# A change to a kernel

A Trainium2 kernel in raw Bass. Each change is traced through the code before it is run; then its result is given, and at the end why.

## The inputs

From the reference program:

~~~python
D_MODEL = 1024
BATCH = 1
SEQ = 512
DEPTH = 1
GRID_W = 64
CTX_LEN = 256
MIX_WIDTH = D_MODEL
HG_WIDTH = MIX_WIDTH // 2
HG_HEADS = 4
HG_KDIM = 128
HG_KEYS = HG_HEADS * HG_KDIM
HG_VDIM = HG_WIDTH // HG_HEADS
SC_WIDTH = MIX_WIDTH - HG_WIDTH
CONV_W = 3
CHUNK = 32
N_EXPERTS = 16
EC_CAPACITY = 2
EXPERT_DFF = 2 * D_MODEL
N_MOD = 6
EPS = 1e-6
IN_COLS = 3 * HG_KEYS + 2 * HG_WIDTH + 3 * SC_WIDTH
PLE_DIM = 256
NSA_HEADS = 8
NSA_GROUPS = 2
NSA_HPG = NSA_HEADS // NSA_GROUPS
HEAD_DIM = 64
CMP_LEN = 32
CMP_STRIDE = 16
CMP_HIDDEN = 256
SEL_LEN = 64
SEL_TOP = 16
WINDOW = 512
Q_BLOCK = 128
FORCE_SCORE = 1e4
CONV_CH = 512
CONV_WIDTH = 31
D_FF = 2816
FFN_CONV_WIDTH = 3
NEG = -1e30
NSA_Q = NSA_HEADS * HEAD_DIM
NSA_KV = 3 * 2 * NSA_GROUPS * HEAD_DIM
NSA_GATE = 3 * NSA_HEADS
CONV_IN = 2 * CONV_CH
MERGE = 2 * D_MODEL
N_IN = NSA_Q + NSA_KV + NSA_GATE + CONV_IN + MERGE
_drawn_inputs = setup_inputs
def setup_inputs(seed=0):
    out = dict(first_inputs(seed))
    for name, value in second_inputs(seed + 1).items():
        if name != "x":
            out[name + "_2"] = value
    return out
def setup_inputs(seed=0):
    import zlib
    import numpy as np
    out = dict(_drawn_inputs(seed))
    spreads = {}
    factors = {'ctx': 7.592,
     'c_ctx': 8.0,
     'norm_mix': 4.583,
     'norm_ffn': 7.118,
     'hg_norm': 8.0,
     'g_mix_2': 2.791,
     'cmp_pos_k_2': 24.063,
     'cmp_pos_v_2': 22.939,
     'conv_b_2': 4.027,
     'conv_ln_g_2': 2.899,
     'conv_ln_b_2': 8.0,
     'b_conv_out_2': 4.956,
     'ffn_conv_b_2': 4.112,
     'g_ple_2': 27.463}
    for name, (base, spread) in spreads.items():
        noise = np.random.default_rng([zlib.crc32(name.encode()), seed]).standard_normal(out[name].shape)
        drawn = base * np.exp(spread * noise) if base else spread * noise
        out[name] = jnp.asarray(drawn.astype(out[name].dtype))
    for name, factor in factors.items():
        out[name] = (out[name] * factor).astype(out[name].dtype)
    return out
~~~

## The kernel

This version passes the check below. Parts that the changes do not touch are left out, as marked.

~~~python
from contextlib import ExitStack
import concourse.bass as bass
from concourse import mybir
F32 = mybir.dt.float32
F32R = mybir.dt.float32r
I32 = mybir.dt.int32
ALU = mybir.AluOpType
ACT = mybir.ActivationFunctionType
AX = mybir.AxisListType
P = 128
T = 512
D = 1024
# ... lines 13 to 15 left out
DMA_SEMS = (*(f"g{i}" for i in range(6)), *(f"cg{i}" for i in range(4)), *(f"zf{i}" for i in range(4)), "x0", "x1", "rows0", "rows", "small", "ctx", "wple", *(f"scale{i}" for i in range(4)), *(f"shift{i}" for i in range(4)), "w0", "w1", "ptok", "gf", "out",
            *(f"m{i}" for i in range(9)), "mx", "my", "mz", "rows2", "mg0", "mg1", "mh0", "mh1", "mq0", "mq1")
SEMS = (
    "hi", "lo_v", "pe_gla",
    "pe_pre", "pe_ada", "pe_proj", "pe_scores", "pe_scan", "pe_inter", "pe_fill", "pe_mix", "pe_route", "pe_gather",
    "pe_half", "pe_up", "pe_down", "pe_comb", "pe_sq", "pe_z", "pe_cmp", "pe_att", "pe_val", "pe_mrg", "pe_ffn", "pe_ple", "pe_fin",
    "consts", "stage0", "cp0", "acc", "a_pre", "v_pre", "adatmp", "adaR", "adaT", "uh", "hx", "ul_v",
    "a_proj", "v_proj", "a_gla", "v_gla", "state", "a_fill", "v_fill", "g_y",
    "a_mix", "v_mix", "xt", "sq", "sqs", "wsq", "a_route", "v_route", "pe_back", "xt_back", "v_gather", "a_up", "v_up", "hT", "ys",
    "a_fin1", "v_fin1", "v_norm", "u2h", "u2l_v", "a_z", "v_z", "taps", "a_cmp", "v_cmp", "a_att", "v_att", "g_att",
    "turned_a", "turned_v", "oh", "ol", "a_mrg", "v_mrg", "a_ffn", "v_ffn", "gh", "gl_v",
# ... lines 27 to 33 left out
def build_program(nc, I, out):
    ctx = ExitStack()
    with ctx:
        s = {n: ctx.enter_context(nc.semaphore("s_" + n)) for n in DMA_SEMS + SEMS}
        at, bank_of, count = {}, {}, {}
        def up(ins, name, *key):
            ins.then_inc(s[name], 1)
            count[name] = at[(name, *key)] = at[name] = count.get(name, 0) + 1
# ... lines 42 to 58 left out
        def mem(n, at_=None):
            if at_ is None:
# ... lines 61 to 98 left out
        XT_AT = cursor[0]
# ... lines 100 to 103 left out
        XT = v3(own(8 * T, XT_AT), 8)
# ... lines 105 to 113 left out
        HF = XT
# ... lines 115 to 137 left out
        sums = mem(512, M + 4096)
        WRm = v3(mem(256, EARLY_AT), 8)
        wk = [mem(512, M + a_)[0:16, :] for a_ in (4608, 4096)]
        earlier = gainrow
# ... lines 142 to 183 left out
        last, ssq, red = small[:, 118:122], small[:, 122:138], small[:, 138:142]
# ... lines 185 to 188 left out
        U2H, U2L = v3(memR(4096, M), 8), v3(memR(4096, M + 4096), 8)
# ... lines 190 to 240 left out
        def lrows(name, src, n, tile):
            r0 = fill_at[tile]
            fill_at[tile] += n
            assert fill_at[tile] <= 128
            (rows1 if tile else rows0).append((stage[r0:r0 + n, tile, :], src))
            col[name] = PT[:, tile, r0:r0 + n]
# ... lines 247 to 278 left out
        def rows(w, r0, nk):
            def parts(slot):
                dst = slot[:, 0:nk * D].rearrange("p (k n) -> p k n", k=nk)
                return [(dst, w[r0:r0 + nk * P, :].rearrange("(k p) n -> p k n", p=P))]
            return parts
# ... lines 284 to 312 left out
        ZF, VI, ZB, QC, GC, GATEC, VC_, GATEB, WO = range(9)
        N1 = len(chunks)
        chunks += [(quartered(cols(win2, 1816, 512)), 4096, True), (cols(win2, 1304, 512), 4096, True),
# ... lines 316 to 319 left out
                   (rows(I["w_conv_out_2"][0], 0, 4), 4096, True), (cols(I["w_out_2"][0], 0, 512), 4096, True),
                   (cols(I["w_out_2"][0], 512, 512), 4096, True)]
        CG, CV, KV, KVG, Q2, CK1, WO2, GA1, GB1, CO2, WO3 = (N1 + i for i in (0, 1, 2, 3, 4, 5, 7, 8, 10, 12, 13))
# ... lines 323 to 326 left out
        PG = len(chunks)
# ... lines 328 to 342 left out
        def quarter(c, i):
            step = chunks[c][1] // 4
            return slice(step * i, step * i + step)
        def a_divide(a, c, pieces=range(4)):
            for i in pieces:
# ... lines 348 to 352 left out
                if (c, i) == (CG, 0):
                    up(a.activation(high_part(c)[:, 0:512], whole(c)[:, 0:512], ACT.Copy), "hi", c, "first")
                    z = slice(512, 1024)
# ... lines 356 to 378 left out
        def sync(sp):
# ... lines 380 to 396 left out
            for dst, src in rows1:
                sp.dma_start(dst, src).then_inc(s["rows"], 16)
# ... lines 399 to 440 left out
            for n in (0, 1, 2, 5, 7, 15, 3, 4, 6, 8, 22, *range(9, 15), *range(16, 22), *range(23, NBLK)):
# ... lines 442 to 465 left out
                if n in HALVED:
                    for half, z in enumerate((slice(0, 2048), slice(2048, 4096))):
# ... lines 468 to 481 left out
                if BEFORE[n] is not None:
# ... lines 483 to 520 left out
        def moe_used(n):
            if n == "ple":
                return ("pe_ple", "e", 7)
            p, r = divmod(n // 2, 12)
            return ("pe_down", p, r - 8) if r >= 8 else ("pe_up", p, r // 4, r % 4)
        def freed(c):
            fixed = {ZF: ("pe_proj", "cgate", 0, 1), VI: ("pe_proj", "vctx", 1), ZB: ("pe_proj", "sigb", 3),
                     QC: ("pe_proj", "q", 3), GC: ("pe_proj", "gtok", 3), GATEC: ("pe_fill", "c", 3),
                     VC_: ("pe_fill", "v", 3), GATEB: ("pe_fill", "b", 3), WO: ("pe_mix", "res", 3),
                     WO + 1: ("pe_mix", "res", 7), CG: ("pe_z", "cg"), CV: ("pe_z", "ci", 3), KV: ("pe_z", "ct", 0),
                     KVG: ("pe_z", "ct", 2), Q2: ("pe_z", "q2", 3), CK1: ("pe_cmp", "rows"), CK1 + 1: ("pe_cmp", "rows"),
                     WO2: ("pe_mrg", "ya", 7), GA1: ("pe_mrg", "ga", 3), GA1 + 1: ("pe_mrg", "ga", 7),
                     CO2: ("pe_mrg", "yb", 7), GB1: ("pe_mrg", "gb", 3), GB1 + 1: ("pe_mrg", "gb", 7),
                     WO3: ("pe_mrg", "wo", 3), WO3 + 1: ("pe_mrg", "wo", 7),
                     PG: ("pe_ple", "pg", 3, 0), PG + 1: ("pe_ple", "pg", 3, 1)}
            if c in fixed:
                return fixed[c]
            if c < DN:
                return ("pe_ffn", "fv", 2 * (c - UP) + 1)
            h, i = divmod(c - DN, 3)
            return ("pe_ffn", "dn", h, KD[i][0] + KD[i][1] - 1)
        def tensor(pe):
            turn = {"order": list(range(8)), "i": 0}
            free, ready = {}, set()
            def after(b):
                if b in free:
                    pe.wait_ge(s[free[b][0]], val(*free[b]))
            def take(key, *reader):
                b = turn["order"][turn["i"] % len(turn["order"])]
                turn["i"] += 1
                after(b)
                free[b], bank_of[key] = reader, b
                return banks[b]
            def claim(b, key, *reader):
                after(b)
                free[b], bank_of[key] = reader, b
                return banks[b]
            def hold(key, *reader):
                o = take(key, *reader)
                i_ = turn["i"] % len(turn["order"])
                turn["order"] = [x_ for x_ in turn["order"][i_:] + turn["order"][:i_] if x_ != bank_of[key]]
                turn["i"] = 0
                return o
            def let_go(key):
                i_ = turn["i"] % len(turn["order"])
                turn["order"] = turn["order"][i_:] + turn["order"][:i_] + [bank_of[key]]
                turn["i"] = 0
            def weights(c, k, nk):
                q = ((k + 1) * 4 - 1) // nk
                for i in (q - 1, q):
                    if i >= 0 and (c, i) not in ready:
                        ready.add((c, i))
                        pe.wait_ge(s["lo_v"], val("lo_v", c, i))
            def three(o, wh, wl, xh, xl, first, last):
                pe.matmul(o, wh, xh, start=first, stop=False)
                pe.matmul(o, wl, xh, start=False, stop=False)
                return pe.matmul(o, wh, xl, start=False, stop=last)
            def three_of_four(os_, ws, xs, first, last):
                (wh, wl), (xh, xl) = ws, xs
                for o, w in zip(os_, wh):
                    pe.matmul(o, w, xh, start=first, stop=False)
                for o, w in zip(os_, wl):
                    pe.matmul(o, w, xh, start=False, stop=False)
                for o, w in zip(os_, wh):
                    ins = pe.matmul(o, w, xl, start=False, stop=last)
                return ins
            def tiles(c, nk):
                n = chunks[c][1] // nk
                return (z[:, 0:nk * n].rearrange("p (k n) -> p k n", k=nk) for z in (high_part(c), low_part(c)))
            def turn_blocks(o, blocks):
                for n, b in enumerate(blocks):
                    k, m = b.shape[0], b.shape[1]
                    ins = pe.transpose(o[:, m * n:m * n + m] if k == P else o[:, k * n:k * n + k], b, ident[0:k, 0:k])
                return ins
            def project(o, c, j, xh, xl, nk=8, m=128, ks=None):
                wh, wl = tiles(c, nk)
                z = slice(128 * j, 128 * j + m)
                for k in ks or range(nk):
                    weights(c, k, nk)
                    ins = three(o, wh[:, k, z], wl[:, k, z], xh[:, k, :], xl[:, k, :], k == 0, k == nk - 1)
                return ins
            def project_tokens(o, c, t, xh, xl):
                wh, wl = tiles(c, 8)
                z = slice(128 * t, 128 * t + 128)
                for k in range(8):
                    weights(c, k, 8)
                    ins = three(o[:, 0:512], xh[:, k, z], xl[:, k, z], wh[:, k, :], wl[:, k, :], k == 0, k == 7)
                return ins
            def run_in(n):
                for _ in range(n):
                    pe.matmul(banks[7][:, 0:256], ident, ones256, start=True, stop=True)
            pe.wait_ge(s["consts"], val("consts", "ones256"))
            run_in(8)
            pe.wait_ge(s["v_pre"], val("v_pre", "identR"))
            for _ in range(16):
                pe.transpose(banks[7][:, 0:128].bitcast(F32R), identR, identR)
            pe.wait_ge(s["rows0"], 16 * len(rows0))
            o = take(("pt",), "v_pre", "pt")
            up(pe.transpose(o[:, 0:128], stage[:, 0, :], ident), "pe_pre", "pt")
            run_in(3)
            def ada_columns(q, a, *bs):
                key = ("ada", q)
                if a == SCALE:
                    claim(bs[0], key, "adatmp", q) if bs else take(key, "adatmp", q)
                o = banks[bank_of[key]]
                pe.wait_ge(s["a_pre"], val("a_pre", "cp"))
                pe.wait_ge(s[f"scale{q}" if a == SCALE else f"shift{q}"], 16)
                z = slice(256 * a, 256 * a + 256)
                for k in range(8):
                    ins = pe.matmul(o[32 * (k % 4):32 * (k % 4) + 32, z], CP[:, k, :], early[q][:, a, k, :],
                                    start=k < 4, stop=k >= 4)
                if a == SHIFT:
                    up(ins, "pe_ada", q)
            def ada_turned(q, *bs):
                o = claim(bs[0], ("adaT", q), "adaT", q) if bs else take(("adaT", q), "adaT", q)
                pe.wait_ge(s["adatmp"], val("adatmp", q))
                pe.wait_ge(s["consts"], val("consts", "sel"))
                t = adatmp[q % 2]
# ... lines 639 to 641 left out
            def tokens_turned(t):
                pe.wait_ge(s["v_pre"], val("v_pre", "xn", t))
                for half in range(2):
                    o = take(("xt", t, half), "v_pre" if half else "a_pre", "xt", t, half)
                    up(turn_blocks(o, [xn[:, t, 512 * half + 128 * j:512 * half + 128 * j + 128] for j in range(4)]),
                       "pe_pre", "xt", t, half)
# ... lines 648 to 658 left out
            def ctx_gate(c, d):
                wh, wl = tiles(c, 8)
                for h2 in range(2):
                    o = take(("cg", d, h2), "a_proj", "cg", d, h2)
                    pe.wait_ge(s["v_proj"], val("v_proj", "hc"))
                    for hh in range(2):
                        z = slice(256 * h2 + 128 * hh, 256 * h2 + 128 * hh + 128)
                        for k in range(8):
                            weights(c, k, 8)
                            ins = three(o[:, 256 * hh:256 * hh + 256], wh[:, k, z], wl[:, k, z], HCH[:, k, :],
# ... lines 669 to 684 left out
            os_ = [take(("sig", h), "a_proj", "sig", h) for h in range(4)]
            wh, wl = tiles(ZF, 8)
            for k in range(8):
# ... lines 688 to 690 left out
                weights(ZF, k, 8)
                pe.wait_ge(s["uh"], val("uh", k))
                pe.wait_ge(s["ul_v"], val("ul_v", k))
                for j in range(4):
# ... lines 695 to 697 left out
                    z = slice(128 * j, 128 * j + 128)
                    ins = three(os_[j][:, :], wh[:, k, z], wl[:, k, z], UH[:, k, :], UL[:, k, :], k == 0, k == 7)
# ... lines 700 to 708 left out
            for t in range(4):
                o = take(("vtok", t), "a_proj", "vtok", t)
                up(project_tokens(o, VI, t, UH, UL), "pe_proj", "vtok", t)
                if t == 0:
                    pe.wait_ge(s["rows"], 16 * len(rows1))
# ... lines 714 to 724 left out
            for h in range(4):
                o = take(("sigb", h), "a_proj", "sigb", h)
                up(project(o[:, :], ZB, h, UH, UL), "pe_proj", "sigb", h)
            ctx_turned(1)
            for h in range(4):
                o = take(("q", h), "a_proj", "q", h)
                up(project(o[:, :], QC, h, UH, UL), "pe_proj", "q", h)
# ... lines 732 to 736 left out
            def ada_rows():
                pe.wait_ge(s["consts"], val("consts", "ones256"))
                pe.wait_ge(s["acc"], val("acc", 31))
                for b in range(2):
# ... lines 741 to 744 left out
                    up(ins, "pe_ada", "rows", b)
# ... lines 746 to 754 left out
            def conv(which, j):
                c, reader = VC_, ("v_fill", "u", j)
                o = take(("cv", which, j), *reader)
                up(project(o[:, :], c, j, UH, UL), "pe_fill", which, j)
            def conv_between(which, j):
                claim(6, ("cv", which, j), *(("v_fill", "yb", j) if which == "b" else ("a_fill", "c", j)))
                up(project(banks[6][:, :], GATEB if which == "b" else GATEC, j, UH, UL), "pe_fill", which, j)
            def gla(d):
                K = gK[d]
                def scored(t):
                    o = take(("sc", d, t), "v_gla", "sc", d, t)
                    for h in range(4):
                        for c in range(2):
                            z = slice(128 * t + 64 * c, 128 * t + 64 * c + 64)
# ... lines 769 to 780 left out
                for t in range(4):
# ... lines 782 to 785 left out
                    for h in range(4):
                        for c in range(2):
                            pp = slice(64 * c, 64 * c + 64)
# ... lines 789 to 794 left out
                def scan_products(q):
                    os_ = [(i, take(("kv", d, i), "state", d, i)) for i in (2 * q, 2 * q + 1) if i < 7]
# ... lines 797 to 799 left out
                    for h in range(4):
                        for i, o in os_:
                            t, c = divmod(7 - i if d else i, 2)
                            pp = slice(64 * c, 64 * c + 64)
# ... lines 804 to 835 left out
            def wout(c, os_, js, ks, first, last_, *ready_key):
                wh, wl = tiles(c, 8)
                for k in ks:
                    weights(c, k, 8)
# ... lines 840 to 843 left out
                    for o, j in zip(os_, js):
                        z = slice(128 * j, 128 * j + 128)
                        ins = three(o[:, :], wh[:, k, z], wl[:, k, z], mixh[k], mixl[k], k == first, k == last_)
# ... lines 847 to 851 left out
            res = [take(("res", j), "xt", "res", j) for j in range(4)]
# ... lines 853 to 877 left out
            def route_sums(d0):
                pe.wait_ge(s["v_route"], val("v_route", "wrm"))
                for d in (d0, d0 + 1):
                    g = 64 * (d % 2)
                    pe.wait_ge(s["sq"], val("sq", 1, d, 0))
                    pe.matmul(st1[g:g + 32, :], WRm[:, d, :], XT[:, d, :], start=d < 2, stop=d > 5)
# ... lines 884 to 892 left out
            for j in range(4):
                o = take(("res", 4 + j), "xt", "res", 4 + j)
# ... lines 895 to 905 left out
            def token_rows(t, half, js=range(4)):
# ... lines 907 to 909 left out
                for j in js:
                    ins = pe.transpose(o[:, 128 * j:128 * j + 128], XT[:, 4 * half + j, 128 * t:128 * t + 128], ident)
# ... lines 912 to 948 left out
            def gather(p, k):
                i = p % 2
                o = take(("xs", p, k), "v_gather", "xs", p, k)[:, 0:128]
                pe.wait_ge(s["v_gather"], val("v_gather", "sp", p, *(() if p else ("first",))))
# ... lines 953 to 964 left out
            def combine(p, d):
                o = take(("cb", p, d), "xt", "moe", p, d)
                if p == 7 and d > 3:
                    pe.wait_ge(s["v_fin1"], val("v_fin1", "ys"))
                else:
                    pe.wait_ge(s["ys"], val("ys", p, 1 if p < 7 else 0 if d else "first"))
# ... lines 971 to 987 left out
            def expert_up(p, kind, k, *between):
                ws = [landed_block(24 * p + 8 * kind + 2 * k + e) for e in range(2)]
                for r in range(2):
                    pe.wait_ge(s["v_gather"], val("v_gather", "xs", p, 2 * k + r))
                    for fc in range(4):
# ... lines 993 to 998 left out
                        if kind == 1 and k == 3 and r == 1 and fc < 3:
                            up(ins, "pe_up", p, "last", fc)
# ... lines 1001 to 1006 left out
                if kind == 1 and k == 3:
                    at["pe_up", p, "last", 3] = at["pe_up", p, kind, k]
# ... lines 1009 to 1103 left out
            def four(c, os_, gen, xh, xl, between=()):
                wh, wl = tiles(c, 8)
                for k in range(8):
                    weights(c, k, 8)
                    if gen:
                        u2_ready(gen, k)
                    else:
                        pe.wait_ge(s["v_mrg"], val("v_mrg", "ml", k))
                    zs = [slice(128 * j, 128 * j + 128) for j in range(4)]
                    ins = three_of_four([o[:, :] for o in os_], ([wh[:, k, z] for z in zs], [wl[:, k, z] for z in zs]),
                                        (xh[:, k, :], xl[:, k, :]), k == 0, k == 7)
# ... lines 1115 to 1121 left out
            wh, wl = tiles(CG, 8)
            cols4 = [slice(128 * j, 128 * j + 128) for j in range(4)]
            for k in range(8):
                pe.wait_ge(s["hi"], val("hi", CG, k // 2 if k else "first"))
                pe.wait_ge(s["u2h"], val("u2h", 1, k))
                for j, z in enumerate(cols4):
                    pe.matmul(cg[j][:, :], wh[:, k, z], U2H[:, k, :], start=k == 0, stop=False)
                pe.wait_ge(s["lo_v"], val("lo_v", CG, k // 2 if k else "first"))
                for j, z in enumerate(cols4):
                    pe.matmul(cg[j][:, :], wl[:, k, z], U2H[:, k, :], start=False, stop=False)
                pe.wait_ge(s["u2l_v"], val("u2l_v", 1, k))
                for j, z in enumerate(cols4):
                    ins = pe.matmul(cg[j][:, :], wh[:, k, z], U2L[:, k, :], start=False, stop=k == 7)
# ... lines 1135 to 1138 left out
            for j in range(4):
# ... lines 1140 to 1151 left out
                up(project(o[:, :], CV, j, U2H, U2L), "pe_z", "ci", j)
            def columns(c, c0, m, i):
                o = take(("ct", i), "a_z", "ct", i)
                wh, wl = tiles(c, 8)
                for k in range(8):
                    weights(c, k, 8)
                    ins = three(o[0:m, :], wh[:, k, c0:c0 + m], wl[:, k, c0:c0 + m], U2H[:, k, :], U2L[:, k, :], k == 0, k == 7)
                up(ins, "pe_z", "ct", i)
            def gate_columns():
                o = take(("ct", 2), "a_z", "ct", 2)
                pe.wait_ge(s["v_z"], val("v_z", "wg"))
                for r in range(2):
                    for g in range(4):
                        ins = pe.matmul(o[32 * g:32 * g + 32, :], WG[:, 2 * g + r, :], XT[:, 2 * g + r, :],
                                        start=r == 0, stop=r == 1)
                up(ins, "pe_z", "ct", 2)
            def to_tokens(i, m):
                o = take(("tk", i), "v_z", "tk", i)
                pe.wait_ge(s["a_z"], val("a_z", "ct", i))
                for t in range(4):
                    z = slice(128 * t, 128 * t + 128)
# ... lines 1173 to 1177 left out
            def scores(un, n):
                i, br = un // 2, un % 2
                ts_ = ([0, 1], [2], [3])[n]
                os_ = [take(("s", un, g, n), "v_att", "s", un, g, ts_[-1]) for g in range(2)]
                for t in ts_:
                    c = 128 * (t == 1)
                    for g in range(2):
                        gp = slice(64 * g, 64 * g + 64)
                        ins = pe.matmul(os_[g][:, c:c + 128 * (t + 1)], q2[gp, i, 128 * t:128 * t + 128],
                                        KR[gp, br, 0:128 * (t + 1)], start=True, stop=True)
                up(ins, "pe_att", "s", un, n)
            for w_ in range(2):
                o = take(("kcat", w_), "v_z", "kcr", w_)
                up(project(o[:, :], KV, w_, U2H, U2L), "pe_z", "kcat", w_)
            o = take(("kz", 0), "v_z", "kz", 0)
            up(project(o[:, :], KV, 2, U2H, U2L), "pe_z", "kz", 0)
            columns(KV, 384, 128, 0)
            o = take(("kz", 1), "v_z", "kz", 1)
            up(project(o[:, :], KVG, 0, U2H, U2L), "pe_z", "kz", 1)
# ... lines 1197 to 1199 left out
            for i in range(4):
                o = take(("q2", i), "a_z", "q2", i)
                up(project(o[:, :], Q2, i, U2H, U2L), "pe_z", "q2", i)
# ... lines 1203 to 1212 left out
            def hidden_rows():
                o = claim(0, ("cm",), "a_cmp", "rows")
# ... lines 1215 to 1220 left out
                up(ins, "pe_cmp", "rows")
            def hidden_turned():
                o = claim(1, ("cmT",), "a_cmp", "hid")
                pe.wait_ge(s["a_cmp"], val("a_cmp", "rows"))
# ... lines 1225 to 1296 left out
                    scores(un + 3, 0)
                if un:
                    values(un - 1)
                if un == 4:
                    compressed_values(0)
                turned(un, 1)
                if un == 0:
                    second_layer()
                if un == 3:
                    compressed_turned()
                if un < 5:
                    scores(un + 3, 1)
                    scores(un + 3, 2)
            values(7)
            turn["order"], turn["i"] = list(range(8)), 0
            for d in range(8):
                wh, wl = tiles(WO2, 4)
                o = take(("ya", d), "a_mrg", "ya", d)
                z = slice(128 * d, 128 * d + 128)
                for i in range(4):
                    weights(WO2, i, 4)
                    pe.wait_ge(s["ol"], val("ol", i))
                    ins = three(o[:, :], wh[:, i, z], wl[:, i, z], OH[:, i, :], OL[:, i, :], i == 0, i == 3)
                up(ins, "pe_mrg", "ya", d)
            for d in range(8):
                c, j = GA1 + d // 4, d % 4
                o = take(("ga", d), "a_mrg", "ga", d)
                if d == 0:
                    for k in range(8):
                        u2_ready(2, k)
                up(project(o[:, :], c, j, U2H, U2L), "pe_mrg", "ga", d)
            for d in range(8):
                o = take(("gb", d), "a_mrg", "gb", d)
                up(project(o[:, :], GB1 + d // 4, d % 4, U2H, U2L), "pe_mrg", "gb", d)
                if d == 2:
                    o = take(("mu",), "v_mrg", "xc", 3)
                    pe.wait_ge(s["v_mrg"], val("v_mrg", "mean", 3))
                    up(pe.matmul(o[:, :], onesC, csq[:, 0, :], start=True, stop=True), "pe_mrg", "mu")
                if d == 4:
                    o = take(("var",), "a_mrg", "var")
                    pe.wait_ge(s["v_mrg"], val("v_mrg", "vs", 3))
                    up(pe.matmul(o[:, :], onesC, csq[:, 0, :], start=True, stop=True), "pe_mrg", "var")
            for d in range(8):
                wh, wl = tiles(CO2, 4)
                o = take(("yb", d), "v_mrg", "gy", d)
                z = slice(128 * d, 128 * d + 128)
                pe.wait_ge(s["v_mrg"], val("v_mrg", "cl"))
                for i in range(4):
                    weights(CO2, i, 4)
                    ins = three(o[:, :], wh[:, i, z], wl[:, i, z], CH[:, i, :], CL[:, i, :], i == 0, i == 3)
                up(ins, "pe_mrg", "yb", d)
            up(four(WO3, [take(("wo", d), "xt", "wo", d) for d in range(4)], 0, U2H, U2L), "pe_mrg", "wo", 3)
            for j in range(4):
                o = take(("wo", 4 + j), "xt", "wo", 4 + j)
                up(project(o[:, :], WO3 + 1, j, U2H, U2L), "pe_mrg", "wo", 4 + j)
            os_ = [take(("fg" if j < 2 else "fv", j % 2), "v_ffn", "sfg" if j < 2 else "sfv", j % 2) for j in range(4)]
            up(four(UP, os_, 3, V2H, V2L, ((square_sum, 3, "a_ffn", "ln"),)), "pe_ffn", "fv", 1)
            for c in range(1, 11):
                for j in range(2):
                    t = 2 * c + j
                    for n, part in enumerate(("fg", "fv")):
                        o = take((part, t), "v_ffn", "s" + part, t)
                        up(project(o[:, :], UP + c, 2 * n + j, V2H, V2L), "pe_ffn", part, t)
            def residual_turned(t, h):
                key, reader = ("ht", t, h), ("v_ple" if h else "a_ple", "ht", t, h)
                o = take(key, *reader) if h else claim(bank_of["dn", t], key, *reader)
                pe.wait_ge(s["xt"], val("xt", "dn", 4 * h + 3))
                up(turn_blocks(o, [XT[:, 4 * h + j, 128 * t:128 * t + 128] for j in range(4)]), "pe_ple", "ht", t, h)
            for h in range(2):
                os_ = [take(("dn", 4 * h + j), "xt", "dn", 4 * h + j) for j in range(4)]
                for i, (k0, nk) in enumerate(KD):
                    c = DN + 3 * h + i
                    wh, wl = tiles(c, nk)
                    for k in range(nk):
                        kk = k0 + k
                        n = 22 * h + kk
                        xh, xl = gh[n % 4]
                        weights(c, k, nk)
                        pe.wait_ge(s["gl_v"], val("gl_v", n))
                        zs = [slice(128 * j, 128 * j + 128) for j in range(4)]
                        ins = three_of_four([o[:, :] for o in os_], ([wh[:, k, z] for z in zs], [wl[:, k, z] for z in zs]),
                                            (xh, xl), kk == 0, kk == 21)
                        up(ins, "pe_ffn", "dn", h, kk)
                        if h and kk in (6, 9, 12, 15):
                            residual_turned(kk // 3 - 2, 0)
            wh, wl = tiles(PG, 8)
            gates = [take(("pg", t, 0), "a_ple", "pg", t, 0) for t in range(4)]
            for k in range(8):
                weights(PG, k, 8)
                u2_ready(4, k)
                for t in range(4):
                    z = slice(128 * t, 128 * t + 128)
                    ins = three(gates[t][:, :], V2H[:, k, z], V2L[:, k, z], wh[:, k, :], wl[:, k, :], k == 0, k == 7)
                    if k == 7:
                        up(ins, "pe_ple", "pg", t, 0)
                if k == 5:
                    o = take(("st", 4), "a_ple", "ln")
                    pe.wait_ge(s["sqs"], val("sqs", 4, 7))
                    for t in range(4):
                        ins = pe.matmul(o[:, 2 * t:2 * t + 2], sum4[:, 128 * t:128 * t + 128], onesD[:, 0:2], start=True, stop=True)
                    up(ins, "pe_sq", 4, 7, 0)
            for t in range(4):
                residual_turned(t, 1)
                o = take(("pg", t, 1), "a_ple", "pg", t, 1)
                up(project_tokens(o, PG + 1, t, V2H, V2L), "pe_ple", "pg", t, 1)
        def scalar(a):
            def bank(*key):
                return banks[bank_of[key]] if key in bank_of else banks[0]
# ... lines 1405 to 1412 left out
            def square(g, d, ready_key, which=0, gain=1.0):
                bufs = (sq1, sq2, sq3, sq4)[g - 1]
                k = len(done[g])
                a.wait_ge(s["xt"], val("xt", *ready_key))
# ... lines 1417 to 1419 left out
                up(a.activation(bufs[k % 2], XT[:, d, :], ACT.Square, scale=gain), "sq", g, d, which)
# ... lines 1421 to 1439 left out
            for t in range(4):
                a.wait_ge(s["pe_pre"], val("pe_pre", "xt", t, 0))
                up(copy(XT[:, 0:4, 128 * t:128 * t + 128], v3(bank("xt", t, 0)[:, :], 4)), "a_pre", "xt", t, 0)
# ... lines 1443 to 1446 left out
            def context_root():
                a.wait_ge(s["ctx"], 16)
                a.wait_ge(s["pe_pre"], val("pe_pre", "xt", 3, 1))
# ... lines 1450 to 1469 left out
            def ctx_gate(d):
# ... lines 1471 to 1481 left out
                a.wait_ge(s["v_proj"], val("v_proj", "last", d))
                for h in range(4):
                    up(a.activation(cB[:, h, :], cB[:, h, :], ACT.Exp, scale=-1.0, bias=last[:, h:h + 1]),
# ... lines 1485 to 1544 left out
            for b in range(2):
                a.wait_ge(s["pe_ada"], val("pe_ada", "rows", b))
# ... lines 1547 to 1576 left out
            for t in range(4):
                z = slice(128 * t, 128 * t + 128)
                a.wait_ge(s["pe_mix"], val("pe_mix", "o", t))
                up(copy(MH[:, :, z], v3(bank("mix", t)[:, :], 4)), "a_mix", "mh", t)
            for t in range(4):
                for half in range(2):
                    a.wait_ge(s["pe_mix"], val("pe_mix", "xr", t, half))
                    up(copy(XT[:, 4 * half:4 * half + 4, 128 * t:128 * t + 128], v3(bank("xr", t, half)[:, :], 4)),
# ... lines 1585 to 1603 left out
            for p in range(8):
# ... lines 1605 to 1614 left out
                for fc in range(5):
# ... lines 1616 to 1618 left out
                    if p == 1 and fc:
                        for j in (2 * fc - 2, 2 * fc - 1):
                            a.wait_ge(s["pe_back"], val("pe_back", j))
                            up(copy(XT[:, j, :], bank("back", j)[:, :]), "xt_back", j)
# ... lines 1623 to 1630 left out
                if p == 7:
                    up(copy(ys[:, 0:128], bank("y", p, 0)[:, 0:128]), "ys", p, "first")
# ... lines 1633 to 1639 left out
            for d in range(8):
                a.wait_ge(s["xt"], val("xt", "moe", 7, d))
                a.wait_ge(s["v_fin1"], val("v_fin1", "gain"))
                up(a.activation(U2H[:, d, :], XT[:, d, :], ACT.Copy, scale=gain12[:, d:d + 1]), "u2h", 1, d)
# ... lines 1644 to 1652 left out
            def normed(gen, d):
                a.wait_ge(s["v_norm"], val("v_norm", gen, d))
                up(copy(U2H[:, d, :], FTS[gen][d % 2]), "u2h", gen, d)
# ... lines 1656 to 1712 left out
            a.wait_ge(s["pe_cmp"], val("pe_cmp", "rows"))
            up(a.activation(hrow, bank("cm")[:, 0:256], ACT.Gelu_apprx_tanh), "a_cmp", "rows")
# ... lines 1715 to 1740 left out
            for d in range(8):
                a.wait_ge(s["pe_mrg"], val("pe_mrg", "ya", d))
# ... lines 1743 to 1745 left out
            for d in range(8):
                a.wait_ge(s["pe_mrg"], val("pe_mrg", "ga", d))
                if d > 1:
                    a.wait_ge(s["v_mrg"], val("v_mrg", "ga", d - 2))
# ... lines 1750 to 1752 left out
            for d in range(8):
                a.wait_ge(s["pe_mrg"], val("pe_mrg", "gb", d))
# ... lines 1755 to 1757 left out
                if d == 3:
                    for j in range(4):
                        a.wait_ge(s["v_mrg"], val("v_mrg", "xc", j))
                        up(a.activation(csq[:, j, :], CO[:, j, :], ACT.Square), "a_mrg", "csq", j)
                if d == 4:
                    a.wait_ge(s["pe_mrg"], val("pe_mrg", "var"))
# ... lines 1764 to 1767 left out
                    for j in range(4):
                        a.wait_ge(s["v_mrg"], val("v_mrg", "xn", j))
# ... lines 1770 to 1773 left out
            for d in range(8):
                a.wait_ge(s["v_mrg"], val("v_mrg", "gm", d))
                up(copy(U2H[:, d, :], YAo[:, d, :]), "a_mrg", "m", d)
                if d < 4:
                    a_divide(a, WO3, [d])
            a_divide(a, WO3 + 1)
            def gained(gen, d, gain, name):
                a.wait_ge(s["xt"], val("xt", name, d))
                up(a.activation(V2H[:, d, :], XT[:, d, :], ACT.Copy, scale=gain[:, d:d + 1]), "u2h", gen, d)
            for d in range(8):
                gained(3, d, col["g_ffn"], "wo")
                square(3, d, ("wo", d))
# ... lines 1786 to 1837 left out
            def gate_of(t, h):
                a.wait_ge(s["pe_ple"], val("pe_ple", "pg", t, h))
                if h:
                    a.wait_ge(s["xt"], val("xt", "pg", t, 0))
                up(a.activation(gate[t], bank("pg", t, h)[:, :], ACT.Sigmoid, scale=rtok4[:, t:t + 1]), "a_ple", "pg", t, h)
            def squares(t, h):
                a.wait_ge(s["xt"], val("xt", "pg", t, h))
# ... lines 1845 to 1869 left out
        def vector(v):
            def bank(*key):
                return banks[bank_of[key]] if key in bank_of else banks[0]
            def own_wait(name):
                v.wait_ge(s[name], max(1, so_far(name)))
# ... lines 1875 to 1896 left out
            def ada_bias(q):
                v.wait_ge(s["pe_ada"], val("pe_ada", "T", q))
                v.wait_ge(s["v_pre"], val("v_pre", "pt"))
                z = slice(2 * q, 2 * q + 2)
# ... lines 1901 to 1904 left out
            for t in range(4):
                v.wait_ge(s["pe_pre"], val("pe_pre", "xt", t, 1))
                up(v.tensor_copy(XT[:, 4:8, 128 * t:128 * t + 128], v3(bank("xt", t, 1)[:, :], 4)), "v_pre", "xt", t, 1)
            def modulation(q):
                z = slice(2 * q, 2 * q + 2)
# ... lines 1910 to 1936 left out
            for q in range(4):
                ada_bias(q)
                modulation(q)
                if q == 0:
                    v.wait_ge(s["a_pre"], val("a_pre", "xt", 3, 0))
# ... lines 1942 to 1958 left out
            def ctx_gate(d):
# ... lines 1960 to 1966 left out
                up(v.tensor_copy(last, cB[:, :, 0 if d else 255]), "v_proj", "last", d)
# ... lines 1968 to 2002 left out
            def gates(d):
# ... lines 2004 to 2013 left out
                first = gB.rearrange("p h (n j c) -> p (h n) j c", j=2, c=32)[:, :, d, :]
                ended = ends.rearrange("p h (n j) -> p (h n) j", j=2)[:, :, d].unsqueeze(2).to_broadcast([P, 32, 32])
                up(v.tensor_tensor(first, first, ended, ALU.subtract), "v_gla", "k", d)
# ... lines 2017 to 2073 left out
            def cleared(d):
                v.wait_ge(*((s["pe_gla"], val("pe_gla", "o", 0, 3)) if d else (s["pe_ada"], val("pe_ada", "rows", 1))))
# ... lines 2076 to 2149 left out
            for t in range(4):
                z = slice(128 * t, 128 * t + 128)
# ... lines 2152 to 2164 left out
            for d in range(8):
# ... lines 2166 to 2170 left out
                if d == 5:
                    v.wait_ge(s["pe_route"], val("pe_route", "mp"))
                    for h in range(2):
                        z = slice(64 * h, 64 * h + 64)
# ... lines 2175 to 2178 left out
                up(v.scalar_tensor_tensor(out=XT[:, d, :], in0=bank("res", d)[:, :], scalar=adaT[:, 16 + d, 0:1],
                                          in1=XT[:, d, :], op0=ALU.mult, op1=ALU.add), "xt", "res", d)
# ... lines 2181 to 2216 left out
            def gather_masks(p):
# ... lines 2218 to 2228 left out
                else:
                    up(v.tensor_tensor(s4[:, 0:2], io[:, 0:2], sl[:, 0:2], ALU.is_equal), "v_gather", "sp", p, "first")
# ... lines 2231 to 2250 left out
            def combine(p, ds):
                for d in ds:
# ... lines 2253 to 2255 left out
                    up(v.scalar_tensor_tensor(out=XT[:, d, :], in0=bank("cb", p, d)[:, :], scalar=adaT[:, 40 + d, 0:1],
                                              in1=XT[:, d, :], op0=ALU.mult, op1=ALU.add), "xt", "moe", p, d)
# ... lines 2258 to 2265 left out
            for p in range(8):
# ... lines 2267 to 2284 left out
                for fc in range(4):
                    v.wait_ge(s["pe_up"], val("pe_up", p, "last", fc))
                    v.wait_ge(s["a_up"], val("a_up", p, fc))
                    o = ab[:, 512 * fc:512 * fc + 512].rearrange("a (k p) -> a p k", k=4)
                    up(v.tensor_tensor(o, bank("up", p, 1, fc).rearrange("a (p k) -> a p k", k=4),
                                       stm[:, fc, :].rearrange("a (p k) -> a p k", k=4), ALU.mult), "v_up", p, fc)
# ... lines 2291 to 2313 left out
            def projected_rest(d):
                v.wait_ge(s["u2h"], val("u2h", 1, d))
                v.wait_ge(s["xt"], val("xt", "moe", 7, d))
                up(v.scalar_tensor_tensor(out=U2L[:, d, :], in0=XT[:, d, :], scalar=gain12[:, d:d + 1],
                                          in1=U2H[:, d, :].bitcast(F32), op0=ALU.mult, op1=ALU.subtract), "u2l_v", 1, d)
# ... lines 2319 to 2322 left out
            first_rest("first", slice(0, 512))
            combine(7, [1])
            projected_rest(0)
            first_rest(0, slice(512, 1024))
# ... lines 2327 to 2334 left out
            def normed(gen, d, gain, r_):
# ... lines 2336 to 2338 left out
                up(v.scalar_tensor_tensor(out=f, in0=XT[:, d, :], scalar=gain[:, d:d + 1], in1=r_, op0=ALU.mult, op1=ALU.mult),
                   "v_norm", gen, d)
            def normed_rest(gen, d):
                v.wait_ge(s["u2h"], val("u2h", gen, d))
                up(v.tensor_tensor(U2L[:, d, :], FTS[gen][d % 2], U2H[:, d, :].bitcast(F32), ALU.subtract), "u2l_v", gen, d)
# ... lines 2344 to 2437 left out
            def weights(un, g):
                su, ri = st[un % 4][:, 8:16], st[un % 4][:, 16:24]
                v.wait_ge(s["a_att"], val("a_att", "s", un, g, 3))
                up(v.reciprocal(ri[:, 4 * g:4 * g + 4], su[:, 4 * g:4 * g + 4]), "v_att", "ri", un, g)
# ... lines 2442 to 2477 left out
            for un in range(3):
# ... lines 2479 to 2481 left out
                if un:
                    weights(un - 1, 0)
                    weights(un - 1, 1)
# ... lines 2485 to 2487 left out
            for un in range(8):
# ... lines 2489 to 2493 left out
                if un < 6:
                    weights(un + 2, 0)
# ... lines 2496 to 2521 left out
                if un < 6:
                    weights(un + 2, 1)
# ... lines 2524 to 2536 left out
            v_divide(v, GA1)
            conv_taps(13)
            for d in range(8):
                v.wait_ge(s["a_mrg"], val("a_mrg", "ga", d))
                up(v.tensor_tensor(YAo[:, d, :], YAo[:, d, :], ytmp[d % 2], ALU.mult), "v_mrg", "ga", d)
                if d in (1, 5):
                    v_divide(v, GA1 + 1 if d == 1 else GB1)
                conv_taps((3, 3, 4, 7, 7, 3, 4, 0)[d])
            conv_taps(124 - tap[0])
            v.wait_ge(s["taps"], val("taps", 3, 30))
            for j in range(1, 4):
                up(v.tensor_tensor(csq[:, 0, :], CO[:, 0, :] if j == 1 else csq[:, 0, :], CO[:, j, :], ALU.add), "v_mrg", "mean", j)
                own_wait("v_mrg")
            v_divide(v, GB1 + 1)
            v.wait_ge(s["pe_mrg"], val("pe_mrg", "mu"))
            for j in range(4):
                up(v.tensor_tensor(CO[:, j, :], CO[:, j, :], bank("mu")[:, :], ALU.subtract), "v_mrg", "xc", j)
            for j in range(1, 4):
                v.wait_ge(s["a_mrg"], val("a_mrg", "csq", j))
                if j > 1:
                    own_wait("v_mrg")
                up(v.tensor_tensor(csq[:, 0, :], csq[:, 0, :], csq[:, j, :], ALU.add), "v_mrg", "vs", j)
            v.wait_ge(s["a_fin1"], val("a_fin1", "r1"))
            for d in range(8):
                up(v.scalar_tensor_tensor(out=XT[:, d, :], in0=XT[:, d, :], scalar=col["norm_final"][:, d:d + 1], in1=r1,
                                          op0=ALU.mult, op1=ALU.mult), "v_z", "x2", d)
            v.wait_ge(s["a_mrg"], val("a_mrg", "rs2"))
            for j in range(4):
                up(v.tensor_tensor(CO[:, j, :], CO[:, j, :], rs2, ALU.mult), "v_mrg", "xn", j)
            v_divide(v, CO2)
            v.wait_ge(s["a_mrg"], val("a_mrg", "ch"))
            up(v.tensor_tensor(CL, CO, CH.bitcast(F32), ALU.subtract), "v_mrg", "cl")
            def merged_rest(d):
                v.wait_ge(s["a_mrg"], val("a_mrg", "m", d))
                up(v.tensor_tensor(U2L[:, d, :], YAo[:, d, :], U2H[:, d, :].bitcast(F32), ALU.subtract), "v_mrg", "ml", d)
            for d in range(8):
                v.wait_ge(s["pe_mrg"], val("pe_mrg", "yb", d))
                up(v.scalar_tensor_tensor(out=YB[d], in0=bank("yb", d)[:, :], scalar=col["b_co"][:, d:d + 1], in1=YB[d],
                                          op0=ALU.add, op1=ALU.mult), "v_mrg", "gy", d)
                own_wait("v_mrg")
                up(v.tensor_tensor(YAo[:, d, :], YAo[:, d, :], YB[d], ALU.add), "v_mrg", "gm", d)
                if d:
                    merged_rest(d - 1)
                if d in (1, 2, 3, 4):
                    v_divide(v, WO3, [d - 1])
            merged_rest(7)
            v_divide(v, WO3 + 1)
            def gained(gen, d, gain):
                v.wait_ge(s["u2h"], val("u2h", gen, d))
                up(v.scalar_tensor_tensor(out=V2L[:, d, :], in0=XT[:, d, :], scalar=gain[:, d:d + 1],
                                          in1=V2H[:, d, :].bitcast(F32), op0=ALU.mult, op1=ALU.subtract), "u2l_v", gen, d)
            for d in range(8):
                v.wait_ge(s["pe_mrg"], val("pe_mrg", "wo", max(3, d)))
                up(v.tensor_tensor(XT[:, d, :], bank("wo", d)[:, :], XT[:, d, :], ALU.add), "xt", "wo", d)
                if d == 3:
                    for d_ in range(4):
                        gained(3, d_, col["g_ffn"])
                        if d_:
                            add_squares(3, d_)
                if d == 4:
                    v_divide(v, UP, [0, 1])
                    gained(3, 4, col["g_ffn"])
                    v_divide(v, UP, [2, 3])
                if d > 4:
                    gained(3, d, col["g_ffn"])
                if d > 3:
                    add_squares(3, d)
            v_divide(v, UP + 1)
            v.wait_ge(s["a_ffn"], val("a_ffn", "rstd"))
            def token_scaled(part, t):
                v.wait_ge(s["pe_ffn"], val("pe_ffn", *(("fv", 1) if t < 2 else (part, t))))
                if t:
                    v.wait_ge(s["v_ffn"], val("v_ffn", part, t - 1))
                up(v.tensor_tensor(scaled_up[part], bank(part, t)[:, :], rstd3, ALU.mult), "v_ffn", "s" + part, t)
            def outer_taps(part, o, t, n):
                w0, w1_ = col["fcw01"][:, n:n + 1], col["fcw01"][:, 44 + n:45 + n]
                b = scaled_up[part]
                v.wait_ge(s["a_ffn"], val("a_ffn", part, t))
                up(v.scalar_tensor_tensor(out=o[:, 1:], in0=b[:, 0:T - 1], scalar=w1_, in1=o[:, 1:], op0=ALU.mult, op1=ALU.add),
                   "v_ffn", part, t, 1)
                own_wait("v_ffn")
                up(v.scalar_tensor_tensor(out=o[:, 2:], in0=b[:, 0:T - 2], scalar=w0, in1=o[:, 2:], op0=ALU.mult, op1=ALU.add),
                   "v_ffn", part, t)
            def hidden_low(n):
                v.wait_ge(s["gh"], val("gh", n))
                up(v.tensor_tensor(gh[n % 4][1], GF[n % 22], gh[n % 4][0].bitcast(F32), ALU.subtract), "gl_v", n)
            for t in range(22):
                if t == 20:
                    hidden_low(0)
                    hidden_low(1)
                token_scaled("fg", t)
                token_scaled("fv", t)
                if t == 20:
                    hidden_low(2)
                    hidden_low(3)
                outer_taps("fg", fg[t % 2], t, t)
                outer_taps("fv", fv[t % 2], t, 22 + t)
                v.wait_ge(s["a_ffn"], val("a_ffn", "gelu", t))
                own_wait("v_ffn")
                up(v.tensor_tensor(GF[t], fg[t % 2], fv[t % 2], ALU.mult), "v_ffn", "gf", t)
                if t > 1 and t % 2 == 0:
                    v_divide(v, UP + t // 2 + 1)
            for n in range(44):
                h, kk = divmod(n, 22)
                if n and n + 3 < 44:
                    hidden_low(n + 3)
# ... lines 2643 to 2649 left out
                if kk == 21:
                    v.wait_ge(s["pe_ffn"], val("pe_ffn", "dn", h, 21))
                    for d in range(4 * h, 4 * h + 4):
                        up(v.tensor_tensor(XT[:, d, :], bank("dn", d)[:, :], XT[:, d, :], ALU.add), "xt", "dn", d)
# ... lines 2654 to 2658 left out
            def added(t, h):
                z = slice(512 * h, 512 * h + 512)
# ... lines 2661 to 2668 left out
                up(v.tensor_tensor(Y[:, t, z], Y[:, t, z], gate[t], ALU.add), "xt", "pg", t, h)
            def final_gain(t, h):
                z = slice(512 * h, 512 * h + 512)
                v.wait_ge(s["gf"], 16)
                v.wait_ge(s["xt"], val("xt", "pg", t, h))
# ... lines 2674 to 2706 left out
        def gpsimd(g):
# ... lines 2708 to 2754 left out
            def weights(un, g_):
                Pb, ri = scored_at(un), st[un % 4][:, 16:24]
                i, br = un // 2, un % 2
                g.wait_ge(s["v_att"], val("v_att", "ri", un, g_))
                if un == 0:
                    g.wait_ge(s["a_z"], val("a_z", "gt"))
                for t in range(4):
                    o = Pb[:, 1280 * g_ + off[t]:1280 * g_ + off[t] + 128 * (t + 1)]
                    j, gi = 4 * g_ + t, 8 * (1 + br) + 4 * g_ + i
                    up(g.tensor_scalar(o, o, ri[:, j:j + 1], GT[:, t, gi:gi + 1], ALU.mult, ALU.mult), "g_att", un, g_, t)
            for un in range(8):
                weights(un, 0)
                weights(un, 1)
# ... lines 2768 to 2799 left out
~~~

## The check

Each version is built for the chip and then run in the instruction-level simulator with its race detector on. The run must end, and the outputs must be finite and agree with the reference within bounds. A version can fail by a data race, a semaphore race, a deadlock, NaN or inf, wrong values, a read of memory that it has not written, or a refusal by the build. The simulator fills memory that was never written with NaN and refuses most reads of bytes that still belong to an earlier tile.

## Change 1, to the kernel above

~~~diff
--- before.py
+++ after.py
@@ -571,18 +571,21 @@
                     if i >= 0 and (c, i) not in ready:
                         ready.add((c, i))
                         pe.wait_ge(s["lo_v"], val("lo_v", c, i))
+            def rows(o, w, x, start, stop):
+                pe.matmul(o, w[0:64, :], x[0:64, :], start=start, stop=False)
+                return pe.matmul(o, w[64:128, :], x[64:128, :], start=False, stop=stop)
             def three(o, wh, wl, xh, xl, first, last):
-                pe.matmul(o, wh, xh, start=first, stop=False)
-                pe.matmul(o, wl, xh, start=False, stop=False)
-                return pe.matmul(o, wh, xl, start=False, stop=last)
+                rows(o, wh, xh, start=first, stop=False)
+                rows(o, wl, xh, start=False, stop=False)
+                return rows(o, wh, xl, start=False, stop=last)
             def three_of_four(os_, ws, xs, first, last):
                 (wh, wl), (xh, xl) = ws, xs
                 for o, w in zip(os_, wh):
-                    pe.matmul(o, w, xh, start=first, stop=False)
+                    rows(o, w, xh, start=first, stop=False)
                 for o, w in zip(os_, wl):
-                    pe.matmul(o, w, xh, start=False, stop=False)
+                    rows(o, w, xh, start=False, stop=False)
                 for o, w in zip(os_, wh):
-                    ins = pe.matmul(o, w, xl, start=False, stop=last)
+                    ins = rows(o, w, xl, start=False, stop=last)
                 return ins
             def tiles(c, nk):
                 n = chunks[c][1] // nk
~~~

### Trace

**Step 1. The diff.**
- Hunk 1a: a new helper `rows(o, w, x, start, stop)` inside `tensor(pe)` issues two matmuls into the same `o`, one over partitions 0:64 of `w` and `x`, one over 64:128.
- Hunk 1b: `three` goes from 3 matmuls to 6. It writes the banks given out by `take` and `claim`, for `project`, `project_tokens`, `ctx_gate`, the ZF loop over `os_[j]`, `columns`, `wout`, "ya", "yb" and "pg".
- Hunk 1c: `three_of_four` goes from 12 matmuls to 24 over four banks, for `four` and the "dn" loop.
- No wait, no buffer and no semaphore name is added. The increments attached by `up` move to the 64:128 matmul.

**Step 2. The name `rows`.** Does it shadow the outer `def rows(w, r0, nk)`? The outer one is called in the `chunks += [...]` list, as in `rows(I["w_conv_out_2"][0], 0, 4)`, in the scope of `build_program`, where the new local is not visible. Inside `tensor`, the printed uses of "rows" are strings such as `s["rows"]` and `("pe_cmp", "rows")`, or other names such as `rows0`. No printed call is captured. The omitted lines of `tensor` cannot be checked.

**Step 3. Arithmetic and flags.** A matmul computes `w.T @ x`, summed over partitions, so the sum over 0:64 plus the sum over 64:128 equals the sum over 0:128. `project` with nk = 8 runs as follows.
- k = 0: six matmuls with `start` True, False, False, False, False, False.
- k = 4: six matmuls, all False for both flags.
- k = 7: `stop` is True only on the sixth.

That is 48 matmuls, with one start and one stop. Both halves write the same partitions and columns of `o`, so the first sets the written-bits on which the second adds. In `three_of_four` each of the four banks gets `start=first` once, on its own 0:64 half. In `ctx_gate` two groups share a bank, `o[:, 0:256]` and `o[:, 256:512]`. Group hh = 0 ends before hh = 1 starts, so the second start clears bits only of a finished sum. If executed one after another, the values match the original up to fp32 summation order.

**Step 4. Operands.** `wh[:, k, z]` is [128, 128] and `xh[:, k, :]` is [128, 512]. The slices give [64, 128] and [64, 512], and both operands start at partition 0, then both at partition 64. The Trainium skill, "TensorE: Matmul & The Clock Gate", states that the row of the tile position comes from where the two operands start in SBUF, at 0, 32, 64 or 96, and that the column comes from the output's start partition. Positions (0, 0) and (64, 0) meet that rule. In `columns`, `o[0:m, :]` still starts at partition 0. The slices read the same bytes as before, under the same names, behind the same waits on `lo_v`, `uh` and `ul_v`, which are issued before the call to `three`. No unwritten byte is read, and the operand positions are legal.

**Step 5. Semaphores.** `rows` returns the 64:128 matmul, `three` returns the last `rows`, and `up` increments once per call as before. For `up(project(o[:, :], ZB, h, UH, UL), "pe_proj", "sigb", h)` the count rises by 1 for each h from 0 to 3, so every `val(...)` keeps its number. Can the increment fire before the 0:64 half ends? The page cited in step 4 states that matmuls start and end in program order, also across tiles, so one increment on the last is sound. Readers on ScalarE and VectorE, and the `freed` keys for weight slots, stay covered. No wait gains or loses an increment, so neither a deadlock nor a semaphore race arises here.

**Step 6. Neighbours on TensorE.** The two lines of `rows` are adjacent, with no wait between them and no increment on the first:

`pe.matmul(o, w[0:64, :], x[0:64, :], start=start, stop=False)`
`return pe.matmul(o, w[64:128, :], x[64:128, :], start=False, stop=stop)`

By step 4 these are different row tiles, and both write all 128 partitions of one bank, so they share all four quadrants and every column. Does queue order keep them apart? Order of start and order of end do not exclude overlap. The same page shows matmuls on different row groups running concurrently, starting about 4 ns apart. The Trainium skill, "PSUM — Partial Sum Buffer", states that different row tiles may not access one bank at the same time, that software has to synchronise them, and that two such writes into one bank and quadrant raised the collision error at 4 or more fp32 columns per matmul. Here each write has 512 columns, or 256 in `ctx_gate`. Nothing in `rows`, `three` or `three_of_four` waits on a TensorE completion. The suspicion holds: these are two unordered writes from different row tiles into one bank.

**Step 7. How often, and where first.** In `three` the row sequence on one bank is 0, 64, 0, 64, 0, 64, which gives five conflicting neighbours per call, plus one more across each step of k. In `three_of_four` the bank changes after every pair, but each pair still shares its bank. The first printed callers are `ctx_gate` and the loop over `os_[j]` with `weights(ZF, k, 8)`. The lines that fix which of them runs first are left out. Either one meets the conflict at k = 0 in its first call, between the matmul with `start=True` and the next.

**Step 8. Contrast with the unchanged row-tiled code.** `scores` alternates `gp = slice(64 * g, 64 * g + 64)` but writes `os_[g]`, with one `take` per g, so each row tile has its own bank. `scan_products` takes one bank per i alongside `pp`, and its matmul lines are left out. `ada_columns`, at `o[32 * (k % 4):32 * (k % 4) + 32, z]`, and `gate_columns`, at `o[32 * g:32 * g + 32, :]`, share a bank across column tiles, which are different quadrants. The new helper is the only printed place where two row tiles alternate on one bank and quadrant.

**Step 9. Remaining places.** The CG loop calls `pe.matmul` directly and is unchanged. No SBUF or PSUM is added, so there is no space sum. The larger instruction count changes timing only, and every cross-engine order rests on the counts of step 5.

**Step 10. Weighing.** The flags, operands, reads and semaphore counts all close. One fault remains: the pair in `rows` writes one PSUM bank from row tiles 0 and 64 with nothing between them. It is present on every schedule, from the first call of `three`. A refusal at build time is possible, but no printed line shows one. A pass would need the race detector to accept queue order on TensorE across row tiles. The forecast is a PSUM bank conflict reported as a data race.

Verdict before the run: it fails with a data race (chance of passing: 22 in 100).

### Result

The version failed with a data race.

~~~text
PsumBankConflict: PSUM bank conflict (core 0): PE WRITE(bank7) and the earlier PE WRITE(bank7) both use PSUM bank 7, partitions 0-31, and nothing orders them: the earlier instruction is PE instruction #84 and engine PE is only synchronized with PE instructions through #80. PSUM collision: two Tensor Engine matmuls from different row tiles (stationary operands at SBUF partitions 0 and 64, tiling mode 64x128) write the same PSUM bank quadrant (partitions 0-127 and 0-127) without ordering. The PE array runs different row tiles of one tiling mode concurrently; on trn2 this is NRT error 1004 (PSUM_COLLISION) at 4 or more fp32 columns per matmul and silently wrong sums at 1-2 columns.
Prior Instruction I-5344 :  PE Matmult wait:S[s_ul_v]>=1 out=[dt.float32@bank7_set:[[512, 128], [1, 512]]] in=[dt.float32r@r_39168_4096_set:[[4096, 64], [1, 512]], dt.float32r@r_4096_4096_set:[[4096, 64], [1, 128]]] start_tensor_calc=True stop_tensor_calc=False tile_size=(64, 128) tile_position=(0, 0) 
Current Instruction I-5345 :  PE Matmult out=[dt.float32@bank7_set:[[512, 128], [1, 512]]] in=[dt.float32r@r_39168_4096_set+262144:[[4096, 64], [1, 512]], dt.float32r@r_4096_4096_set+262144:[[4096, 64], [1, 128]]] start_tensor_calc=False stop_tensor_calc=False tile_size=(64, 128) tile_position=(64, 0) 
~~~

## Trying a fix

Step 6 already found this fault. PE #84 (I-5344, tile position (0, 0)) and I-5345 (position (64, 0)) are the two matmuls of `rows` into bank7. PE is synchronized with itself only through #80, so the 0:64 write is not ordered before the 64:128 write.

~~~diff
--- before.py
+++ after.py
@@ -17,5 +17,5 @@
             *(f"m{i}" for i in range(9)), "mx", "my", "mz", "rows2", "mg0", "mg1", "mh0", "mh1", "mq0", "mq1")
 SEMS = (
-    "hi", "lo_v", "pe_gla",
+    "hi", "lo_v", "pe_gla", "pe_rows",
     "pe_pre", "pe_ada", "pe_proj", "pe_scores", "pe_scan", "pe_inter", "pe_fill", "pe_mix", "pe_route", "pe_gather",
     "pe_half", "pe_up", "pe_down", "pe_comb", "pe_sq", "pe_z", "pe_cmp", "pe_att", "pe_val", "pe_mrg", "pe_ffn", "pe_ple", "pe_fin",
@@ -541,5 +541,5 @@
             return ("pe_ffn", "dn", h, KD[i][0] + KD[i][1] - 1)
         def tensor(pe):
-            turn = {"order": list(range(8)), "i": 0}
+            turn = {"order": list(range(8)), "i": 0, "n": 0}
             free, ready = {}, set()
             def after(b):
@@ -572,19 +572,20 @@
                         ready.add((c, i))
                         pe.wait_ge(s["lo_v"], val("lo_v", c, i))
-            def rows(o, w, x, start, stop):
-                pe.matmul(o, w[0:64, :], x[0:64, :], start=start, stop=False)
-                return pe.matmul(o, w[64:128, :], x[64:128, :], start=False, stop=stop)
             def three(o, wh, wl, xh, xl, first, last):
-                rows(o, wh, xh, start=first, stop=False)
-                rows(o, wl, xh, start=False, stop=False)
-                return rows(o, wh, xl, start=False, stop=last)
+                return three_of_four([o], ([wh], [wl]), (xh, xl), first, last)
             def three_of_four(os_, ws, xs, first, last):
                 (wh, wl), (xh, xl) = ws, xs
-                for o, w in zip(os_, wh):
-                    rows(o, w, xh, start=first, stop=False)
-                for o, w in zip(os_, wl):
-                    rows(o, w, xh, start=False, stop=False)
-                for o, w in zip(os_, wh):
-                    ins = rows(o, w, xl, start=False, stop=last)
+                halves = [slice(0, 64), slice(64, 128)]
+                if turn["n"] % 2:
+                    halves.reverse()
+                for h, r in enumerate(halves):
+                    if h:
+                        ins.then_inc(s["pe_rows"], 1)
+                        turn["n"] += 1
+                        pe.wait_ge(s["pe_rows"], turn["n"])
+                    for n, (ws_, x) in enumerate(((wh, xh), (wl, xh), (wh, xl))):
+                        for o, w in zip(os_, ws_):
+                            ins = pe.matmul(o, w[r, :], x[r, :], start=first and h == 0 and n == 0,
+                                            stop=last and h == 1 and n == 2)
                 return ins
             def tiles(c, nk):
~~~

Each call finishes its products on one row half, waits for their completion, then does the other half. The next call begins on the half just used, so consecutive calls on one bank need no further wait. A bank revisited after another call is covered by that call's wait. Start and stop stay single per bank. The returned matmul still carries only the caller's increment. Risks are the left-out semaphore total and left-out callers that mix row tiles. Chance of passing: 84 in 100.

The patched version passed the check.

The run confirms that the self-wait between halves, together with starting each call on the half used last, satisfies the race detector and keeps the values within bounds; the patched version was not run on a chip. It cures the fault and keeps the 64-row split. It gives up overlap between a call's two halves, also across different banks in `three_of_four`, where the wait falls after twelve matmuls. The direct matmuls of the CG loop span all partitions and need no mending.

## Why change 1 failed

The rule is the one cited in step 6 from the Trainium skill, "PSUM — Partial Sum Buffer": different row tiles may not write one bank and quadrant at the same time, and software has to order them. In the kernel before the change, these products span all 128 partitions, so no second row tile exists. A chip would be harmed too: the page gives error 1004 at 4 or more fp32 columns (not run on a chip).

The trace in hindsight. Step 6 decided it. Step 5 holds: `up` increments once per call as before, and program order makes the increment sound without preventing overlap. The patched version relies on the same completion order, since one increment stands for every matmul before it. Step 7 left the first caller open on left-out lines: the 512 columns exclude `ctx_gate`, which writes 256, and the `s_ul_v` wait makes the ZF loop likely. The result settles both doubts of step 10: the build accepted the operands, and queue order on TensorE did not count across row tiles. Steps 2 and 8 rested partly on left-out lines.

To carry over. When a change splits a matmul's contraction into partition ranges such as 0:64 and 64:128, check where each piece writes: pieces from different row tiles of one tiling mode that would write one PSUM bank and quadrant need a completion wait or an explicit drain between them, or separate banks, because program order on TensorE does not keep them from overlapping.
